# A change to a kernel

A Trainium2 kernel in Tile. Each change is traced through the code before it is run; then its result is given, and at the end why.

## The inputs

From the reference program:

~~~python
D_MODEL = 1024
BATCH = 1
SEQ = 256
DEPTH = 2
DEC_BATCH = 1
DEC_SEQ = 1024
PAST_LEN = 256
GRID_W = 64
POOL_WINDOWS = (2, 4, 8, 16)
N_POOL_GROUPS = len(POOL_WINDOWS)
POOL_WIDTH = D_MODEL // 4
POOL_GROUP = POOL_WIDTH // N_POOL_GROUPS
ATTN_WIDTH = D_MODEL // 2
N_HEADS = 4
V_DIM = ATTN_WIDTH // N_HEADS
QK_DIM = V_DIM // 2
Q_BLOCK = 128
ROPE_BASE = 10000.0
ROPE_AXIS_DIM = QK_DIM // 2
CHUNK = 128
SGU_WIDTH = D_MODEL // 4
SGU_GROUPS = 4
SGU_GROUP_DIM = SGU_WIDTH // SGU_GROUPS
QK_WIDTH = N_HEADS * 2 * QK_DIM
IN_WIDTH = POOL_WIDTH + 2 * QK_WIDTH + ATTN_WIDTH + 2 * SGU_WIDTH
MIX_WIDTH = POOL_WIDTH + ATTN_WIDTH + SGU_WIDTH
SPLITS = (POOL_WIDTH, POOL_WIDTH + QK_WIDTH, POOL_WIDTH + 2 * QK_WIDTH,
          POOL_WIDTH + 2 * QK_WIDTH + ATTN_WIDTH)
D_FF = -(-8 * D_MODEL // (3 * 256)) * 256
N_MOD = 6
EPS = 1e-6
kernel_name = "hybrid_pool_diffattn_sgu_prefix_dit_step"
~~~

The reference program's inputs, by name, type and shape:

~~~text
x_prompt: float32 [1, 256, 1024]
x_sample: float32 [1, 1024, 1024]
cache_k: float32 [1, 2, 256, 4, 128]
cache_v: float32 [1, 2, 256, 4, 128]
c: float32 [1, 1024]
c_ctx: float32 [1024]
norm1_g: float32 [2, 1024]
w_ada: float32 [2, 1024, 6144]
b_ada: float32 [2, 6144]
w_in: float32 [2, 1024, 2304]
w_pool: float32 [2, 4, 64, 64]
pool_scale: float32 [2, 256]
lam_q1: float32 [2, 64]
lam_k1: float32 [2, 64]
lam_q2: float32 [2, 64]
lam_k2: float32 [2, 64]
subln_g: float32 [2, 128]
sgu_norm_g: float32 [2, 256]
w_sgu: float32 [2, 4, 128, 128]
b_sgu: float32 [2, 4, 128]
w_out: float32 [2, 1024, 1024]
norm2_g: float32 [2, 1024]
w_ffn_in: float32 [2, 1024, 5632]
w_ffn_out: float32 [2, 2816, 1024]
final_g: float32 [1024]
~~~

## The kernel

This version passes the check below. Parts that the changes do not touch are left out, as marked.

~~~python
import math
from contextlib import ExitStack
import numpy as np
import concourse.bass as bass
import concourse.bacc as bacc
import concourse.tile as tile
from concourse import mybir
from concourse.bass_utils import run_bass_kernel_spmd
F32 = mybir.dt.float32
F32R = mybir.dt.float32r
AF = mybir.ActivationFunctionType
ALU = mybir.AluOpType
AX = mybir.AxisListType
PSUM = bass.MemoryType.PSUM
DRAM = bass.MemoryType.DRAM
P = 128
D = 1024
KD = D // P
DEPTH = 2
SEQ = 256
DEC = 1024
T = SEQ + DEC
PAST = 256
NH = 4
DFF = 2816
NF = DFF // P
NKEY = PAST + DEC
GRID_W = 64
EPS = 1e-6
CH = ((0, 256), (256, 512), (768, 512))
COND = (0, 1, 1)
WINDOWS = (2, 4, 8, 16)
PADW = 8 + SEQ + 8 + DEC + 8
PADO = (8, 8 + SEQ + 8, 8 + SEQ + 8 + 512)
SWAP = [(i + 16) % 32 for i in range(32)]
C_N1, C_N2, C_NF = 0, 16, 32
C_ADA, C_PS, C_SUB, C_BS = 40, 136, 140, 142
C_IW, C_RT = 150, 152
NCOL = 152 + 2 * 16
def build(tc, d):
    nc = tc.nc
    V, S, G, PE = nc.vector, nc.scalar, nc.gpsimd, nc.tensor
    top = ExitStack()
    cp = top.enter_context(tc.tile_pool(name="cp", bufs=1))
    sm = top.enter_context(tc.tile_pool(name="sm", bufs=2))
    wp = top.enter_context(tc.tile_pool(name="wp", bufs=1))
    actp = top.enter_context(tc.tile_pool(name="actp", bufs=1))
    psb = top.enter_context(tc.tile_pool(name="psb", bufs=2, space=PSUM))
    dr = top.enter_context(tc.tile_pool(name="dr", bufs=1, space=DRAM))
    top.enter_context(tc.manual_schedule(engines={mybir.EngineType.PE}))
    uid = [0]
    def nm(s):
        uid[0] += 1
        return f"{s}_{uid[0]}"
    def opened(stack, name, **kw):
        return stack.enter_context(tc.tile_pool(name=nm(name), bufs=1, reuse_waits="tile", **kw))
    def psum(tag="b", pool=None):
        return (pool or psb).tile([P, 512], F32, tag=tag, name=nm("ps"))
    condr = cp.tile([P, KD, 2], F32, name="condr")
    nc.sync.dma_start(condr, d["condT"])
    cols = cp.tile([P, NCOL], F32, name="cols")
    nc.scalar.dma_start(cols, d["cols"])
    ident = cp.tile([P, P], F32, name="ident")
    nc.scalar.dma_start(ident, d["ident"])
    misc = cp.tile([P, 10], F32, name="misc")
# ... lines 66 to 72 left out
    mods = [cp.tile([P, 48, 2], F32, name=f"mod{l}") for l in range(DEPTH)]
    A1 = [cp.tile([P, KD, 2], F32, name=f"A1_{l}") for l in range(DEPTH)]
    A2 = [cp.tile([P, KD, 2], F32, name=f"A2_{l}") for l in range(DEPTH)]
    KS = [dr.tile([2, NH, P, SEQ + NKEY], F32R, name=f"KS{l}") for l in range(DEPTH)]
    QS = [dr.tile([2, NH, P, T], F32R, name=f"QS{l}") for l in range(DEPTH)]
    VS = [dr.tile([T, NH * P], F32, name=f"VS{l}") for l in range(DEPTH)]
    MS = [dr.tile([2, 4, P, T], F32R, name=f"MS{l}") for l in range(DEPTH)]
    XS = dr.tile([D, T], F32, name="XS")
    def ld(dst, src):
        nc.sync.dma_start(dst.bitcast(F32), src.bitcast(F32))
    def raw_slab(src):
        raw = wp.tile([P, 1024], F32, tag="raw", bufs=2, name=nm("raw"))
        nc.sync.dma_start(raw, src)
        return raw
    def split(hi, lo, src):
        S.copy(hi, src)
        V.tensor_sub(lo, src, hi.bitcast(F32))
    def load_w(src):
        raw = raw_slab(src)
        w = wp.tile([P, 2, 1024], F32R, tag="w", bufs=4, name=nm("w"))
        split(w[:, 0], w[:, 1], raw)
        return w
    def mm3(ps, ops):
        n = 3 * len(ops)
        i = 0
        for wh, wl, xh, xl in ops:
            for a, b in ((wl, xh), (wh, xl), (wh, xh)):
                PE.matmul(ps, lhsT=a, rhs=b, start=(i == 0), stop=(i == n - 1))
                i += 1
    def wslice(w, k):
        return w[:, 0, k * P:(k + 1) * P], w[:, 1, k * P:(k + 1) * P]
    def proj(ps, w, h):
        mm3(ps, [wslice(w, k) + (h[:, 0, k], h[:, 1, k]) for k in range(KD)])
    def act_tiles(nme):
        return [actp.tile([P, 2, KD, n], F32R, tag=f"act{c}", name=nm(nme))
                for c, (t0, n) in enumerate(CH)]
    def rsqrt(r, t, v, eps, eps_col):
        S.activation(r, v, AF.Sqrt, bias=eps_col)
        V.reciprocal(r, r)
        V.scalar_tensor_tensor(t, in0=v, scalar=eps, in1=r, op0=ALU.add, op1=ALU.mult)
        V.scalar_tensor_tensor(t, in0=t, scalar=-0.5, in1=r, op0=ALU.mult, op1=ALU.mult)
        V.scalar_tensor_tensor(r, in0=t, scalar=1.5, in1=r, op0=ALU.add, op1=ALU.mult)
    scond = cp.tile([P, KD, 32], F32, name="scond")
    V.memset(scond, 0.0)
    S.activation(scond[:, :, 0:2], condr, AF.Silu)
    def ada_first(pool):
        ps = psum()
        for k in range(KD):
            for u in range(2):
                wt = pool.tile([P, 1024], F32, tag="adaw", bufs=5, name=nm("adaw"))
# ... lines 123 to 127 left out
        row = pool.tile([P, 512], F32, tag="nt", bufs=2, name=nm("adar"))
        S.copy(row, ps)
        pt = psb.tile([P, 4, 4, 32], F32, tag="b", name=nm("adat"))
# ... lines 131 to 136 left out
    def ada_cond(pool):
        condb = pool.tile([P, 2, D], F32, name=nm("condb"))
        nc.gpsimd.dma_start(condb, d["cond"].partition_broadcast(P))
        S.activation(condb, condb, AF.Silu)
        return condb
    def ada_row(l, j, condb, pool, tag):
        wt = raw_slab(d["w_adaT"][l, j])
        junk = pool.tile([P, 512], F32, tag=tag, bufs=2, name=nm("adaj"))
        for q in range(2):
            acc = cols[:, C_ADA + l * 48 + j:C_ADA + l * 48 + j + 1]
            for u in range(2):
                o = mods[l][:, j, q:q + 1]
                V.tensor_tensor_reduce(
                    out=junk, in0=wt[:, u * 512:(u + 1) * 512], in1=condb[:, q, u * 512:(u + 1) * 512],
                    scale=1.0, scalar=acc, op0=ALU.mult, op1=ALU.add, accum_out=o)
                acc = o
    def gain(dst, l, col, g0):
        for q in range(2):
            V.scalar_tensor_tensor(
                dst[:, :, q], in0=mods[l][:, g0:g0 + KD, q], scalar=1.0,
                in1=cols[:, col:col + KD], op0=ALU.add, op1=ALU.mult)
    class Norm:
        def __init__(self, pool, acc, x, c):
            self.pool, self.x, self.c, self.n = pool, x, c, CH[c][1]
            self.acc = acc
        def sq(self, k, eng):
            if k == 0:
                S.activation(self.acc, self.x[:, 0], AF.Square)
            else:
                t = self.pool.tile([P, 512], F32, tag="nt", bufs=2, name=nm("nsq"))[:, :self.n]
                S.activation(t, self.x[:, k], AF.Square)
                eng.tensor_add(self.acc, self.acc, t)
        def sqs(self):
            for k in range(KD):
                self.sq(k, V if k % 2 else G)
        def stat(self):
            nt = self.n // P
            st = psb.tile([P, 4, 2], F32, tag="b", name=nm("nst"))
            for i in range(nt):
                PE.matmul(st[:, i], lhsT=self.acc[:, i * P:(i + 1) * P], rhs=ones_d, start=True, stop=True)
            self.rs = sm.tile([P, 4], F32, tag="nrs", name=nm("nrs"))
            t = sm.tile([P, 4], F32, tag="nrt", name=nm("nrt"))
            rsqrt(self.rs[:, :nt], t[:, :nt], st[:, :nt, 0], EPS, epst)
        def rows(self):
            self.rb = psum()[:, :self.n]
            for i in range(self.n // P):
                PE.transpose(self.rb[:, i * P:(i + 1) * P], self.rs[:, i:i + 1].to_broadcast([P, P]), ident)
        def mod(self, h, l, Ag, sh0):
            self.rows()
            q = COND[self.c]
            for k in range(KD):
                t = self.pool.tile([P, 512], F32, tag="nt", bufs=2, name=nm("nt"))[:, :self.n]
                V.scalar_tensor_tensor(t, in0=self.x[:, k], scalar=Ag[l][:, k, q:q + 1], in1=self.rb,
                                       op0=ALU.mult, op1=ALU.mult)
                sh = mods[l][:, sh0 + k, q:q + 1]
                S.activation(h[:, 0, k], t, AF.Identity, bias=sh)
                V.scalar_tensor_tensor(h[:, 1, k], in0=t, scalar=sh, in1=h[:, 0, k].bitcast(F32),
                                       op0=ALU.add, op1=ALU.subtract)
    def norms(pool, xs, bufs=3):
        acc = pool.tile([P, 2, T], F32, tag="ft", bufs=bufs, name=nm("nacc"))
        return [Norm(pool, acc[:, 0, t0:t0 + n], xs[c], c) for c, (t0, n) in enumerate(CH)]
    def lam_setup(pool, l):
        lamv = pool.tile([P, 320], F32, tag="wsr", name=nm("lamv"))
        nc.gpsimd.dma_start(lamv[:, :256], d["lamv"][l].partition_broadcast(P))
        e = sm.tile([P, 2], F32, tag="le", name=nm("le"))
        for i in range(2):
            b = 2 * i * 64
            V.tensor_tensor_reduce(out=lamv[:, 256:], in0=lamv[:, b:b + 64], in1=lamv[:, b + 64:b + 128],
                                   scale=1.0, scalar=0.0, op0=ALU.mult, op1=ALU.add,
                                   accum_out=e[:, i:i + 1])
        S.activation(e, e, AF.Exp)
        li = 0.8 - 0.6 * math.exp(-0.3 * l)
        t = sm.tile([P, 1], F32, tag="lt", name=nm("lt"))
        V.tensor_sub(t, e[:, 0:1], e[:, 1:2])
        V.tensor_scalar(nlam[l], t, li, -1.0, op0=ALU.add, op1=ALU.mult)
        V.tensor_scalar_mul(subg[l], cols[:, C_SUB + l:C_SUB + l + 1], 1.0 - li)
    def scores(ps, kb, aq, m, q0, nkey):
        for o in range(0, nkey, 512):
            n = min(512, nkey - o)
            for p in range(2):
                PE.matmul(ps[:, o:o + n], lhsT=aq[:, m, q0:q0 + P], rhs=kb[m][1 - p][:, o:o + n],
                          start=(p == 0), stop=(p == 1))
    def row_max(ps, st, m, nkey):
        V.reduce_max(st[:, m:m + 1], ps[:, :nkey], axis=AX.X, negate=True)
    def row_exp(E, ps, st, m, nkey):
        S.activation(E, ps[:, :nkey], AF.Exp, bias=st[:, m:m + 1], accum_out=st[:, 2 + m:3 + m])
    def combine(l, E, st):
        c = sm.tile([P, 2], F32, tag="ac", name=nm("ac"))
        V.reciprocal(c[:, 0:1], st[:, 3:4])
        V.scalar_tensor_tensor(c[:, 1:2], in0=st[:, 2:3], scalar=nlam[l], in1=c[:, 0:1],
                               op0=ALU.mult, op1=ALU.mult)
        V.scalar_tensor_tensor(E[0], in0=E[1], scalar=c[:, 1:2], in1=E[0], op0=ALU.mult, op1=ALU.add)
    def flip(pool, E, b, nb, bufs=3):
        tp = psum()
        for i in range(nb):
            PE.transpose(tp[:, i * P:(i + 1) * P], E[0][:, (b + i) * P:(b + i + 1) * P], ident)
        pt = pool.tile([P, 512], F32, tag="pt", bufs=bufs, name=nm("pt"))
        S.copy(pt[:, :nb * P], tp[:, :nb * P])
        return pt
    def weigh(o, pt, vt, b, nb, nk):
        for i in range(nb):
            PE.matmul(o[:, :P], lhsT=vt(b + i), rhs=pt[:, i * P:(i + 1) * P],
                      start=(b + i == 0), stop=(b + i == nk - 1))
    def out_stat(pool, o, s1, var, bufs=2):
        ps = psb.tile([P, 8, 2], F32, tag="b", name=nm("ost"))
        for b in range(2):
            sq = pool.tile([P, 512], F32, tag="oy", bufs=bufs, name=nm("osq"))
            S.activation(sq, o[:, b * 512:(b + 1) * 512], AF.Square)
            for i in range(4):
                PE.matmul(ps[:, 4 * b + i], lhsT=sq[:, i * P:(i + 1) * P], rhs=ones_e,
                          start=True, stop=True)
        V.tensor_mul(var, s1, s1)
        V.scalar_tensor_tensor(var, in0=var, scalar=EPS, in1=ps[:, :, 0], op0=ALU.mult, op1=ALU.add)
    def out_norm(l, y, o, r):
        rb = psum()
        for i in range(4):
            PE.transpose(rb[:, i * P:(i + 1) * P], r[:, i:i + 1].to_broadcast([P, P]), ident)
        V.scalar_tensor_tensor(y, in0=o, scalar=subg[l], in1=rb, op0=ALU.mult, op1=ALU.mult)
    def load_x(pools, src):
        out = []
        for c, (t0, n) in enumerate(CH):
            x = pools[c].tile([P, KD, n], F32, name=nm("x"))
            out.append((x, lambda x=x, t0=t0, n=n: nc.sync.dma_start(
                x, src[:, t0:t0 + n].rearrange("(k p) t -> p k t", p=P))))
        return [o[0] for o in out], [o[1] for o in out]
# ... lines 262 to 269 left out
    gain(A1[0], 0, C_N1, KD)
    ns[0].stat()
    ns[0].mod(hs[0], 0, A1, 0)
    uvw = [load_w(d["w_vuv"][0, 1, j]) for j in range(4)]
# ... lines 274 to 278 left out
    for l in range(DEPTH):
# ... lines 280 to 282 left out
        def apsum():
            return pa.tile([P, 512], F32, tag="a", bufs=6, name=nm("pa"))
        def token_mm(w, c, i):
            ps = apsum()
            mm3(ps, [(hs[c][:, 0, k, i * P:(i + 1) * P], hs[c][:, 1, k, i * P:(i + 1) * P],
                      w[k // 2][:, 0, (k % 2) * 512:(k % 2 + 1) * 512],
                      w[k // 2][:, 1, (k % 2) * 512:(k % 2 + 1) * 512]) for k in range(KD)])
            return ps
        def hook():
            if hooks:
                hooks.pop(0)()
                if not hooks:
                    xp.close()
        uv = {}
        order = [(c, i) for c in range(2) for i in range(CH[c][1] // P)]
# ... lines 298 to 308 left out
        rows = list(range(2 * KD, 4 * KD)) if l == 0 else []
        def ada_some(n):
            for _ in range(min(n, len(rows))):
                ada_row(0, rows.pop(0), condb, ap, "vt")
        sgg = gp.tile([P, 256], F32, name=nm("sgg"))
        nc.gpsimd.dma_start(sgg, d["sgu_g"][l].partition_broadcast(P))
        wsr = gp.tile([P, 4, P], F32, tag="wsr", name=nm("wsr"))
        nc.gpsimd.dma_start(wsr, d["w_sgu"][l])
        wsg = gp.tile([P, 2, 4, P], F32R, name=nm("wsg"))
        split(wsg[:, 0], wsg[:, 1], wsr)
        def stage(c, j, hl):
            t0, n = CH[c]
            for i in range(2):
                nc.gpsimd.dma_start(MS[l][i, j, :, t0:t0 + n], hl[:, i])
        gl, vn, vh = {}, {}, {}
        def uv_tile(c, i):
            if i == 0:
                gl[c] = gp.tile([P, 4, 512], F32, tag="gl", bufs=2, name=nm("gl"))
            ps = uv.pop((c, i)) if (c, i) in uv else token_mm(uvw, c, i)
            S.activation(gl[c][:, i], ps, AF.Gelu_apprx_tanh)
        def sgu_norm(c):
            nt = CH[c][1] // P
            g = gl[c]
            mv = sm.tile([P, 4, 2], F32, tag="smv", name=nm("smv"))
            for i in range(nt):
                bs = sm.tile([P, 6], F32, tag="sbs", name=nm("sbs"))
                V.bn_stats(bs, g[:, i, 256:512])
                V.bn_aggr(mv[:, i], bs)
            rs = sm.tile([P, 4], F32, tag="srs", name=nm("srs"))
            rt = sm.tile([P, 4], F32, tag="srt", name=nm("srt"))
            rsqrt(rs[:, :nt], rt[:, :nt], mv[:, :nt, 1], EPS, epst)
            vn[c] = gp.tile([P, 4, 256], F32, tag="vn", name=nm("vn"))
            for i in range(nt):
                V.tensor_scalar(vn[c][:, i], g[:, i, 256:512], mv[:, i, 0:1], rs[:, i:i + 1],
                                op0=ALU.subtract, op1=ALU.mult)
                G.tensor_mul(vn[c][:, i], vn[c][:, i], sgg)
            vh[c] = gp.tile([P, 2, 4, 256], F32R, tag="vh", name=nm("vh"))
            split(vh[c][:, 0, :nt], vh[c][:, 1, :nt], vn[c][:, :nt])
        def sgu_mix(c):
            nt = CH[c][1] // P
            for g in range(4):
                gs = slice(g * 64, (g + 1) * 64)
                ps = apsum().rearrange("p (a b) -> p a b", b=64)[:, :nt]
                mm3(ps, [(wsg[:, 0, g], wsg[:, 1, g], vh[c][:, 0, :nt, gs], vh[c][:, 1, :nt, gs])])
                V.scalar_tensor_tensor(vn[c][:, :nt, gs], in0=ps,
                                       scalar=cols[:, C_BS + l * 4 + g:C_BS + l * 4 + g + 1],
                                       in1=gl[c][:, :nt, gs], op0=ALU.add, op1=ALU.mult)
        def sgu_out(c):
            n = CH[c][1]
            for j in range(2):
                ps = apsum()
                for i in range(n // P):
                    PE.transpose(ps[:, i * P:(i + 1) * P], vn[c][:, i, j * P:(j + 1) * P], ident)
                ev = ap.tile([P, 2, 512], F32R, tag="ev", bufs=2, name=nm("ev"))[:, :, :n]
                split(ev[:, 0], ev[:, 1], ps[:, :n])
                stage(c, 2 + j, ev)
        px, psa, psb_ = {}, {}, {}
        def pool_proj(j, w, c):
            if c == 0:
                px[j] = pp.tile([P, PADW], F32, tag="xpd", name=nm("xpd"))
                G.memset(px[j], 0.0)
            ps = apsum()[:, :CH[c][1]]
            proj(ps, w, hs[c])
            S.copy(px[j][:, PADO[c]:PADO[c] + CH[c][1]], ps)
        halves = (slice(0, 64), slice(64, 128))
        def pool_sums(j):
            x = px[j]
            sa = psa[j] = pp.tile([P, PADW], F32, tag="sa", name=nm("sa"))
            sb = psb_[j] = pp.tile([P, PADW], F32, tag="sb", name=nm("sb"))
            V.tensor_add(sa[:, 1:PADW], x[:, 0:PADW - 1], x[:, 1:PADW])
            if j == 0:
                V.tensor_add(sb[64:, 2:PADW - 1], sa[64:, 1:PADW - 2], sa[64:, 3:PADW])
            else:
                V.tensor_add(sb[:, 2:PADW - 1], sa[:, 1:PADW - 2], sa[:, 3:PADW])
                V.tensor_add(sa[:, 4:PADW - 3], sb[:, 2:PADW - 5], sb[:, 6:PADW - 1])
                V.tensor_add(sb[64:, 8:PADW - 7], sa[64:, 4:PADW - 11], sa[64:, 12:PADW - 3])
            for half, s in zip(halves, (sa, sb)):
                rt = C_RT + j * 16
                for lo_, ln in ((PADO[0], SEQ), (PADO[1], DEC)):
                    V.tensor_mul(s[half, lo_:lo_ + 8], s[half, lo_:lo_ + 8], cols[half, rt:rt + 8])
                    V.tensor_mul(s[half, lo_ + ln - 8:lo_ + ln], s[half, lo_ + ln - 8:lo_ + ln],
                                 cols[half, rt + 8:rt + 16])
                V.scalar_tensor_tensor(s[half, 8:PADW - 8], in0=s[half, 8:PADW - 8],
                                       scalar=cols[half, C_IW + j:C_IW + j + 1],
                                       in1=x[half, 8:PADW - 8], op0=ALU.mult, op1=ALU.subtract)
        def pool_out(j, c):
            n = CH[c][1]
            scl = cols[:, C_PS + l * 2 + j:C_PS + l * 2 + j + 1]
            hl = ap.tile([P, 2, 512], F32R, tag="ev", bufs=2, name=nm("ph"))[:, :, :n]
            for half, s in zip(halves, (psa[j], psb_[j])):
                split(hl[half, 0], hl[half, 1], s[half, PADO[c]:PADO[c] + n])
            def fin():
                ps = apsum()[:, :n]
                mm3(ps, [(wpl[:, 0, j], wpl[:, 1, j], hl[:, 0], hl[:, 1])])
                ev = ap.tile([P, 2, 512], F32R, tag="ev", bufs=2, name=nm("ev"))[:, :, :n]
                S.mul(ev[:, 0], ps, scl)
                V.scalar_tensor_tensor(ev[:, 1], in0=ps, scalar=scl, in1=ev[:, 0].bitcast(F32),
                                       op0=ALU.mult, op1=ALU.subtract)
                stage(c, j, ev)
            return fin
        for i in range(2):
            uv_tile(0, i)
        sgu_norm(0)
        uv_tile(1, 0)
        uv_tile(1, 1)
        sgu_mix(0)
        uv_tile(1, 2)
        sgu_out(0)
        uv_tile(1, 3)
        ada_some(2)
        lam_setup(gp, l)
        wpr = gp.tile([P, 2, P], F32, tag="wsr", name=nm("wpr"))
        nc.gpsimd.dma_start(wpr, d["w_pool"][l])
        wpl = gp.tile([P, 2, 2, P], F32R, name=nm("wpl"))
        split(wpl[:, 0], wpl[:, 1], wpr)
        sgu_norm(1)
        uv_tile(2, 0)
        uv_tile(2, 1)
        sgu_mix(1)
        uv_tile(2, 2)
        sgu_out(1)
        uv_tile(2, 3)
        ada_some(2)
        sgu_norm(2)
        w = load_w(d["w_in"][l, 0])
        pool_proj(0, w, 0)
        pool_proj(0, w, 1)
        sgu_mix(2)
        pool_proj(0, w, 2)
        sgu_out(2)
        pool_sums(0)
        for h in range(NH):
            ckr = gp.tile([P, PAST], F32, tag="wsr", name=nm("ckr"))
            nc.gpsimd.dma_start(ckr, d["ckT"][l, h])
            ckh = gp.tile([P, 2, PAST], F32R, tag="ckh", name=nm("ckh"))
            split(ckh[:, 0], ckh[:, 1], ckr)
            for i in range(2):
                nc.gpsimd.dma_start(KS[l][i, h, :, SEQ:SEQ + PAST], ckh[:, i])
        w = load_w(d["w_in"][l, 1])
        fins = [pool_out(0, c) for c in range(1)]
        for c in range(3):
            pool_proj(1, w, c)
            fins.pop(0)()
            if c < 2:
                fins.append(pool_out(0, c + 1))
        pool_sums(1)
        ada_some(2)
        vw = [load_w(d["w_vuv"][l, 0, j]) for j in range(4)]
        nt_done = 0
        for c, (t0, n) in enumerate(CH):
            for i in range(n // P):
                ps = token_mm(vw, c, i)
                vt = ap.tile([P, 512], F32, tag="vt", bufs=2, name=nm("vt"))
                S.copy(vt, ps)
                nc.gpsimd.dma_start(VS[l][t0 + i * P:t0 + (i + 1) * P], vt)
                if c == 0:
                    nc.gpsimd.dma_start(d["nv"][l, i * P:(i + 1) * P], vt)
                if 3 <= nt_done < 6:
                    pool_out(1, nt_done - 3)()
                nt_done += 1
                ada_some(1)
        ada_some(len(rows))
        cs.close()
        sub.close()
# ... lines 473 to 475 left out
        cos = qp.tile([P, DEC], F32, name=nm("cos"))
        nc.sync.dma_start(cos, d["cos"])
        sin = qp.tile([P, DEC], F32, name=nm("sin"))
        nc.sync.dma_start(sin, d["sin"])
        def qk_evict(ps, h, c, isq):
            t0, n = CH[c]
            sc = 0.125 if isq else 1.0
            ev = ap.tile([P, 2, 512], F32R, tag="ev", bufs=2, name=nm("ev"))[:, :, :n]
            if c == 0:
                if not isq:
                    kr = ap.tile([P, 512], F32, tag="vt", bufs=2, name=nm("kr"))[:, :n]
                    S.copy(kr, ps)
                    nc.gpsimd.dma_start(d["nk"][l, h], kr)
                src = ps
            else:
                o = t0 - SEQ
                src = qp.tile([P, 512], F32, tag="qc", bufs=2, name=nm("qc"))
                V.tensor_mul(src, ps, cos[:, o:o + n])
                sh = qp.tile([P, 512], F32, tag="qs", bufs=2, name=nm("qs"))
                V.stream_shuffle(sh, ps, mask=SWAP)
                V.tensor_mul(sh, sh, sin[:, o:o + n])
                V.tensor_add(src, src, sh)
            S.mul(ev[:, 0], src, sc)
            V.scalar_tensor_tensor(ev[:, 1], in0=src, scalar=sc, in1=ev[:, 0].bitcast(F32),
                                   op0=ALU.mult, op1=ALU.subtract)
            for i in range(2):
                if isq:
                    nc.gpsimd.dma_start(QS[l][i, h, :, t0:t0 + n], ev[:, i])
                else:
                    k0 = 0 if c == 0 else PAST + t0
                    nc.gpsimd.dma_start(KS[l][i, h, :, k0:k0 + n], ev[:, i])
        def load_kb(pool, h, k0, n, tag, bufs):
            kb = []
            for m in range(2):
                row = []
                for i in range(2):
                    t = pool.tile([P, n], F32R, tag=tag, bufs=bufs, name=nm("kb"))
                    for r in range(2):
                        ld(t[r * 64:(r + 1) * 64], KS[l][i, h, m * 64:(m + 1) * 64, k0:k0 + n])
                    row.append(t)
                kb.append(row)
            return kb
        def load_q(h, t0):
            aq = kp.tile([P, 2, 256], F32R, tag="aq", bufs=2, name=nm("aq"))
            for m in range(2):
                for i in range(2):
                    ld(aq[i * 64:(i + 1) * 64, m], QS[l][i, h, m * 64:(m + 1) * 64, t0:t0 + 256])
            return aq
        o_ctx = op.tile([P, 1024], F32, tag="o", name=nm("o"))
        st_ctx = op.tile([P, 8, 4], F32, tag="st", name=nm("st"))
        var = op.tile([P, 2, NH, 8], F32, tag="var", name=nm("var"))
        rinv = op.tile([P, 2, NH, 8], F32, tag="rinv", name=nm("rinv"))
        def ctx_scores(h):
            kb = load_kb(qp, h, 0, SEQ, "kbp", 8)
            aq = load_q(h, 0)
            vp = qp.tile([P, 2, P], F32, tag="vp", bufs=2, name=nm("vp"))
            nc.sync.dma_start(vp, VS[l][0:SEQ, h * P:(h + 1) * P].rearrange("(a p) e -> p a e", p=P))
            Es = []
            for i in range(2):
                Et = qp.tile([P, 2, SEQ], F32, tag="E", bufs=3, name=nm("E"))
                E = [Et[:, m] for m in range(2)]
# ... lines 537 to 546 left out
        def ctx_pv(h, Es, vp):
            for i in range(2):
                pt = flip(qp, Es[i], 0, 2, 2)
                o = psum()
                weigh(o, pt, lambda a: vp[:, a], 0, 2, 2)
                q = 2 * h + i
                V.tensor_copy(o_ctx[:, q * P:(q + 1) * P], o[:, :P])
        def ctx_out(b):
            out_norm(l, o_ctx[:, b * 512:(b + 1) * 512], o_ctx[:, b * 512:(b + 1) * 512],
                     rinv[:, 0, 0, b * 4:b * 4 + 4])
        for isq in (False, True):
            ws = [load_w(d["w_in"][l, 2 + (0 if isq else 4) + h]) for h in range(NH)]
            pend = None
            for c, (t0, n) in enumerate(CH):
                for h in range(NH):
                    ps = apsum()[:, :n]
                    proj(ps, ws[h], hs[c])
                    qk_evict(ps, h, c, isq)
                    if isq and c == 1:
                        if h:
                            ctx_pv(h - 1, *pend)
                        pend = ctx_scores(h)
                    if isq and c == 2:
                        if h == 0:
                            ctx_pv(NH - 1, *pend)
                        if h == 1:
                            out_stat(qp, o_ctx, st_ctx[:, :, 2], var[:, 0, 0], 1)
                            t = sm.tile([P, 8], F32, tag="ort", name=nm("ort"))
# ... lines 575 to 579 left out
        bo = opened(ab, "bo")
        ph = ExitStack()
        bp = opened(ph, "bp")
        sps = opened(ph, "sps", space=PSUM)
        mix = act_tiles("mix")
# ... lines 585 to 587 left out
        var_s = var[:, 1]
        o_all = []
        man = ExitStack()
        man.enter_context(tc.manual_schedule())
        tiles = {}
        def tile_pv(j, stg):
            h, E, vt, o, st, i, nu = tiles[j]
            vg = lambda a: vt[a // 5][:, a % 5]
            if stg == "t0":
                nu["p0"] = flip(bp, E, 0, 4)
            if stg == "t1":
                nu["p1"] = flip(bp, E, 4, 4)
            if stg == "v0":
                nu["o"] = psum()
                weigh(nu["o"], nu["p0"], vg, 0, 4, 10)
            if stg == "t2":
                nu["p2"] = flip(bp, E, 8, 2)
            if stg == "v1":
                weigh(nu["o"], nu["p1"], vg, 4, 4, 10)
            if stg == "v2":
                weigh(nu["o"], nu["p2"], vg, 8, 2, 10)
                V.tensor_copy(o[:, i * P:(i + 1) * P], nu["o"][:, :P])
                if i == 7:
                    out_stat(bo, o, st[:, :, 2], var_s[:, h])
                del tiles[j]
        NQ = 8 * NH
        for j in range(NQ + 3):
            if j < NQ:
                h, i = divmod(j, 8)
                if i == 0:
                    kb = load_kb(kp, h, SEQ, NKEY, "kb", 5)
                    aq = load_q(h, SEQ)
                    vt = [bp.tile([P, 5, P], F32, tag="vt", bufs=3, name=nm("vt")) for _ in range(2)]
                    hc = slice(h * P, (h + 1) * P)
                    nc.sync.dma_start(vt[0][:, :2], d["cv"][l, :, hc].rearrange("(a p) e -> p a e", p=P))
                    nc.sync.dma_start(vt[0][:, 2:], VS[l][SEQ:SEQ + 3 * P, hc].rearrange("(a p) e -> p a e", p=P))
                    nc.sync.dma_start(vt[1], VS[l][SEQ + 3 * P:, hc].rearrange("(a p) e -> p a e", p=P))
                    o = bo.tile([P, 1024], F32, tag="o", bufs=NH - 1, name=nm("o")) if h < NH - 1 else \
                        op.tile([P, 1024], F32, tag="o", name=nm("o"))
                    st = bo.tile([P, 8, 4], F32, tag="st", bufs=2, name=nm("st"))
                    o_all.append(o)
                    if h == 0:
                        if True:
                            for c, (t0, n) in enumerate(CH):
                                for x in range(2):
                                    for y in range(4):
                                        ld(mix[c][:, x, (0, 1, 6, 7)[y]], MS[l][x, y, :, t0:t0 + n])
                elif i % 2 == 0:
                    aq = load_q(h, SEQ + i * P)
                E = [bp.tile([P, NKEY], F32, tag="E0", bufs=3, name=nm("E")), None]
                tiles[j] = (h, E, vt, o, st, i, {})
                S0 = sps.tile([P, 1536], F32, tag="S0", name=nm("S0"))
                scores(S0, kb, aq, 0, (i % 2) * P, NKEY)
                row_max(S0, st[:, i], 0, NKEY)
            if 0 <= j - 1 < NQ:
                pE, pst, pS1 = prev
                pE[1] = bp.tile([P, NKEY], F32, tag="E1", name=nm("E"))
                row_exp(pE[1], pS1, pst, 1, NKEY)
            if 0 <= j - 2 < NQ:
                tile_pv(j - 2, "t0")
            if 0 <= j - 3 < NQ:
                tile_pv(j - 3, "v2")
            if 0 <= j - 2 < NQ:
                tile_pv(j - 2, "t1")
            if j < NQ:
                row_exp(E[0], S0, st[:, i], 0, NKEY)
            if 0 <= j - 1 < NQ:
                combine(l, prev[0], prev[1])
            if j < NQ:
                S1 = sps.tile([P, 1536], F32, tag="S1", name=nm("S1"))
                scores(S1, kb, aq, 1, (i % 2) * P, NKEY)
                row_max(S1, st[:, i], 1, NKEY)
            if 0 <= j - 2 < NQ:
                for stg in ("v0", "t2", "v1"):
                    tile_pv(j - 2, stg)
            if j < NQ:
                prev = (E, st[:, i], S1)
# ... lines 665 to 673 left out
        def fpsum(n):
            return fps.tile([P, 512], F32, tag="f", bufs=6, name=nm("f"))[:, :n]
        def add_x(c, m, ps, g0):
            V.scalar_tensor_tensor(xs[c][:, m], in0=ps, scalar=mods[l][:, g0 + m, COND[c]:COND[c] + 1],
                                   in1=xs[c][:, m], op0=ALU.mult, op1=ALU.add)
        def w_out(c, m, w):
            ps = fpsum(CH[c][1])
            proj(ps, w, mix[c])
            add_x(c, m, ps, 2 * KD)
        ot = bo.tile([P, NH, 8], F32, tag="ot", name=nm("ot"))
        rsqrt(rinv[:, 1], ot, var_s, 0.0, zerot)
        def mix_out(c, h):
            b = c - 1
            y = bo.tile([P, 512], F32, tag="oy", bufs=2, name=nm("oy"))
            out_norm(l, y, o_all[h][:, b * 512:(b + 1) * 512], rinv[:, 1, h, b * 4:b * 4 + 4])
            split(mix[c][:, 0, 2 + h], mix[c][:, 1, 2 + h], y)
        ws = [load_w(d["w_out"][l, m]) for m in range(4)]
        for m in range(4):
            w_out(0, m, ws[m])
            mix_out(1 + m // 2, 2 * (m % 2))
            mix_out(1 + m // 2, 2 * (m % 2) + 1)
# ... lines 695 to 697 left out
        if l == 0:
            condb = ada_cond(opened(xp, "cb", side="right"))
            rows2 = [(0, j) for j in range(4 * KD, 6 * KD)] + [(1, j) for j in range(6 * KD)]
        def ada_next(n):
            for _ in range(min(n, len(rows2))):
                ada_row(*rows2.pop(0), condb, fp, "nt")
        for c in (1, 2):
            for m in range(4):
                w_out(c, m, ws[m])
                ada_next(1)
        ws = [load_w(d["w_out"][l, 4 + m]) for m in range(4)]
        ns = norms(fp, xs)
        h2 = act_tiles("h2")
        for c in range(3):
            for m in range(4):
                w_out(c, 4 + m, ws[m])
                if c == 0:
                    ns[c].sq(m, G)
                    ada_next(2)
                    if m == 3:
                        ns[c].sq(4, G)
                else:
                    ns[c].sq(2 * m, G)
                    ns[c].sq(2 * m + 1, V)
# ... lines 722 to 728 left out
                    if m == 2:
                        ns[c - 1].mod(h2[c - 1], l, A2, 3 * KD)
        hooks = [ns[2].stat, lambda: ns[2].mod(h2[2], l, A2, 3 * KD)]
        def gate_up(f, hooks=()):
            wg = load_w(d["w_fi"][l, f, 0])
            wu = load_w(d["w_fi"][l, f, 1])
            ft = fp.tile([P, 2, T], F32R, tag="ft", bufs=3, name=nm("ft"))
            for c, (t0, n) in enumerate(CH):
                pg = fpsum(n)
                proj(pg, wg, h2[c])
                pu = fpsum(n)
                proj(pu, wu, h2[c])
                sg = fp.tile([P, 512], F32, tag="nt", bufs=2, name=nm("sg"))[:, :n]
                S.activation(sg, pg, AF.Silu)
                V.tensor_mul(sg, sg, pu)
                split(ft[:, 0, t0:t0 + n], ft[:, 1, t0:t0 + n], sg)
                if hooks:
                    hooks.pop(0)()
            ada_next(3)
            return ft
        def ffn_out(f0, fts):
            ws = [load_w(d["w_fo"][l, (f0 + i) * P:(f0 + i + 1) * P]) for i in range(2)]
            last = f0 == NF - 2
            order = [(c, m) for c in range(3) for m in range(KD)] if last else \
                    [(c, m) for m in range(KD) for c in range(3)]
            if last:
                nn = norms(fp, xs)
                hn = act_tiles("h1") if l + 1 < DEPTH else None
            for c, m in order:
                t0, n = CH[c]
                ps = fpsum(n)
                mm3(ps, [wslice(ws[i], m) + (fts[i][:, 0, t0:t0 + n], fts[i][:, 1, t0:t0 + n])
                         for i in range(2)])
                add_x(c, m, ps, 5 * KD)
                if last:
                    nn[c].sq(m, V if m % 2 else G)
                    if c and m == 2:
                        nn[c - 1].stat()
                    if c and m == 4:
                        finish(nn[c - 1], hn)
            return (nn, hn) if last else None
        def finish(n, hn, l=l, fp=fp):
            t0, w = CH[n.c]
            if l + 1 < DEPTH:
                nc.gpsimd.dma_start(XS[:, t0:t0 + w].rearrange("(k p) t -> p k t", p=P), n.x)
                n.mod(hn[n.c], l + 1, A1, 0)
                return
            n.rows()
            for k in range(KD):
                t = fp.tile([P, 512], F32, tag="nt", bufs=2, name=nm("yo"))[:, :w]
                V.scalar_tensor_tensor(t, in0=n.x[:, k], scalar=cols[:, C_NF + k:C_NF + k + 1], in1=n.rb,
                                       op0=ALU.mult, op1=ALU.mult)
                nc.sync.dma_start(d["yT"][k * P:(k + 1) * P, t0:t0 + w], t)
# ... lines 782 to 790 left out
        nn, hn = ffn_out(NF - 2, fts)
        fs.close()
        if l + 1 < DEPTH:
            hs = hn
            uvw = [load_w(d["w_vuv"][l + 1, 1, j]) for j in range(4)]
            hooks = [nn[2].stat, lambda f=finish, n=nn[2], h=hn: f(n, h)]
        else:
            nn[2].stat()
            finish(nn[2], None)
            xp.close()
    top.close()
def rope_tables():
    n_rows = DEC // GRID_W
    rows = np.repeat(np.arange(n_rows), GRID_W).astype(np.float32)
    colsv = np.tile(np.arange(GRID_W), n_rows).astype(np.float32)
    inv = (1.0 / (10000.0 ** (np.arange(0, 32, 2, dtype=np.float32) / 32))).astype(np.float32)
    cos = np.zeros((P, DEC), np.float32)
    sin = np.zeros((P, DEC), np.float32)
    for p in range(P):
        r = p % 64
        pos = rows if r < 32 else colsv
        a = (pos * inv[r % 16]).astype(np.float32)
        cos[p] = np.cos(a)
        sin[p] = np.sin(a) * (-1.0 if (r % 32) < 16 else 1.0)
    return cos, sin
def pool_consts():
    iw = np.zeros((P, 2), np.float32)
    rt = np.zeros((P, 2, 16), np.float32)
    t = np.arange(SEQ)
    for g, w in enumerate(WINDOWS):
        cnt = np.clip(t + w - w // 2, 0, SEQ) - np.clip(t - w // 2, 0, SEQ)
        j, o = g // 2, (g % 2) * 64
        iw[o:o + 64, j] = 1.0 / w
        rt[o:o + 64, j, :8] = w / cnt[:8]
        rt[o:o + 64, j, 8:] = w / cnt[-8:]
    return iw, rt
# ... lines 827 to 835 left out
    def kt(w):
        w = w.reshape(DEPTH, KD, P, -1, P)
        return f(w.transpose(0, 3, 2, 1, 4).reshape(DEPTH, -1, P, D))
# ... lines 839 to 873 left out
OUTS = {"yT": (D, T), "nk": (DEPTH, NH, P, SEQ), "nv": (DEPTH, SEQ, NH * P)}
def kernel(**inputs):
# ... lines 876 to 878 left out
    for k, v in arrays.items():
        d[k] = nc.dram_tensor(k, v.shape, F32, kind="ExternalInput").ap()
    for k, s in OUTS.items():
        d[k] = nc.dram_tensor(k, s, F32, kind="ExternalOutput").ap()
# ... lines 883 to 892 left out
~~~

## The check

Each version is built for the chip and then run in the instruction-level simulator with its race detector on. The run must end, and the outputs must be finite and agree with the reference within bounds. A version can fail by a data race, a semaphore race, a deadlock, NaN or inf, wrong values, a read of memory that it has not written, or a refusal by the build. The simulator fills memory that was never written with NaN and refuses most reads of bytes that still belong to an earlier tile. Tile gives a tile its slot at its first write; tiles of one tag take their slots in the order in which the code first writes them, while other ready work may be reordered; a deadlock over slots is found when the kernel is built.

## Change 1, to the kernel above

~~~diff
--- before.py
+++ after.py
@@ -87,11 +87,30 @@
     def split(hi, lo, src):
         S.copy(hi, src)
         V.tensor_sub(lo, src, hi.bitcast(F32))
-    def load_w(src):
-        raw = raw_slab(src)
-        w = wp.tile([P, 2, 1024], F32R, tag="w", bufs=4, name=nm("w"))
-        split(w[:, 0], w[:, 1], raw)
-        return w
+    queue, ready = [], []
+    def want(l):
+        queue.extend(d["w_vuv"][l, 1, j] for j in range(4))
+        queue.extend(d["w_in"][l, j] for j in range(2))
+        queue.extend(d["w_vuv"][l, 0, j] for j in range(4))
+        queue.extend(d["w_in"][l, 6 + h] for h in range(NH))
+        queue.extend(d["w_in"][l, 2 + h] for h in range(NH))
+        queue.extend(d["w_out"][l, m] for m in range(8))
+        for f in range(NF + 1):
+            if f < NF:
+                queue.extend(d["w_fi"][l, f, i] for i in range(2))
+            if f >= 2 and f % 2 == 0:
+                queue.extend(d["w_fo"][l, (f - 2 + i) * P:(f - 1 + i) * P] for i in range(2))
+    def fetch(n):
+        while queue and len(ready) < n:
+            raw = raw_slab(queue.pop(0))
+            w = wp.tile([P, 2, 1024], F32R, tag="w", bufs=4, name=nm("w"))
+            split(w[:, 0], w[:, 1], raw)
+            ready.append(w)
+    def load_w(n):
+        fetch(4)
+        return [ready.pop(0) for _ in range(n)]
+    for l in range(DEPTH):
+        want(l)
     def mm3(ps, ops):
         n = 3 * len(ops)
         i = 0
@@ -210,8 +229,10 @@
         V.tensor_sub(t, e[:, 0:1], e[:, 1:2])
         V.tensor_scalar(nlam[l], t, li, -1.0, op0=ALU.add, op1=ALU.mult)
         V.tensor_scalar_mul(subg[l], cols[:, C_SUB + l:C_SUB + l + 1], 1.0 - li)
-    def scores(ps, kb, aq, m, q0, nkey):
+    def scores(ps, kb, aq, m, q0, nkey, mid=None):
         for o in range(0, nkey, 512):
+            if o == 1024 and mid:
+                mid()
             n = min(512, nkey - o)
             for p in range(2):
                 PE.matmul(ps[:, o:o + n], lhsT=aq[:, m, q0:q0 + P], rhs=kb[m][1 - p][:, o:o + n],
@@ -270,7 +291,7 @@
     gain(A1[0], 0, C_N1, KD)
     ns[0].stat()
     ns[0].mod(hs[0], 0, A1, 0)
-    uvw = [load_w(d["w_vuv"][0, 1, j]) for j in range(4)]
+    uvw = load_w(4)
     go[1]()
     go[2]()
     ns[1].sqs()
@@ -409,34 +430,34 @@
         for i in range(2):
             uv_tile(0, i)
         sgu_norm(0)
-        uv_tile(1, 0)
-        uv_tile(1, 1)
-        sgu_mix(0)
-        uv_tile(1, 2)
-        sgu_out(0)
-        uv_tile(1, 3)
-        ada_some(2)
+        for i in range(4):
+            uv_tile(1, i)
         lam_setup(gp, l)
         wpr = gp.tile([P, 2, P], F32, tag="wsr", name=nm("wpr"))
         nc.gpsimd.dma_start(wpr, d["w_pool"][l])
         wpl = gp.tile([P, 2, 2, P], F32R, name=nm("wpl"))
         split(wpl[:, 0], wpl[:, 1], wpr)
-        sgu_norm(1)
+        sgu_mix(0)
         uv_tile(2, 0)
         uv_tile(2, 1)
+        sgu_out(0)
+        sgu_norm(1)
+        uv_tile(2, 2)
+        uv_tile(2, 3)
         sgu_mix(1)
-        uv_tile(2, 2)
-        sgu_out(1)
-        uv_tile(2, 3)
-        ada_some(2)
-        sgu_norm(2)
-        w = load_w(d["w_in"][l, 0])
+        w = load_w(1)[0]
         pool_proj(0, w, 0)
         pool_proj(0, w, 1)
+        sgu_out(1)
+        sgu_norm(2)
+        pool_proj(0, w, 2)
+        pool_sums(0)
+        ada_some(1)
+        w = load_w(1)[0]
+        pool_proj(1, w, 0)
+        pool_proj(1, w, 1)
         sgu_mix(2)
-        pool_proj(0, w, 2)
-        sgu_out(2)
-        pool_sums(0)
+        ada_some(1)
         for h in range(NH):
             ckr = gp.tile([P, PAST], F32, tag="wsr", name=nm("ckr"))
             nc.gpsimd.dma_start(ckr, d["ckT"][l, h])
@@ -444,16 +465,9 @@
             split(ckh[:, 0], ckh[:, 1], ckr)
             for i in range(2):
                 nc.gpsimd.dma_start(KS[l][i, h, :, SEQ:SEQ + PAST], ckh[:, i])
-        w = load_w(d["w_in"][l, 1])
-        fins = [pool_out(0, c) for c in range(1)]
-        for c in range(3):
-            pool_proj(1, w, c)
-            fins.pop(0)()
-            if c < 2:
-                fins.append(pool_out(0, c + 1))
-        pool_sums(1)
-        ada_some(2)
-        vw = [load_w(d["w_vuv"][l, 0, j]) for j in range(4)]
+        pool_proj(1, w, 2)
+        sgu_out(2)
+        vw = load_w(4)
         nt_done = 0
         for c, (t0, n) in enumerate(CH):
             for i in range(n // P):
@@ -463,8 +477,18 @@
                 nc.gpsimd.dma_start(VS[l][t0 + i * P:t0 + (i + 1) * P], vt)
                 if c == 0:
                     nc.gpsimd.dma_start(d["nv"][l, i * P:(i + 1) * P], vt)
-                if 3 <= nt_done < 6:
-                    pool_out(1, nt_done - 3)()
+                if nt_done < 6:
+                    if nt_done >= 1 and nt_done <= 3:
+                        fin()
+                    if nt_done < 3:
+                        fin = pool_out(0, nt_done)
+                    if nt_done == 3:
+                        pool_sums(1)
+                if nt_done >= 6:
+                    if nt_done >= 7:
+                        fin()
+                    if nt_done < 9:
+                        fin = pool_out(1, nt_done - 6)
                 nt_done += 1
                 ada_some(1)
         ada_some(len(rows))
@@ -555,12 +579,14 @@
             out_norm(l, o_ctx[:, b * 512:(b + 1) * 512], o_ctx[:, b * 512:(b + 1) * 512],
                      rinv[:, 0, 0, b * 4:b * 4 + 4])
         for isq in (False, True):
-            ws = [load_w(d["w_in"][l, 2 + (0 if isq else 4) + h]) for h in range(NH)]
+            ws = load_w(4)
             pend = None
             for c, (t0, n) in enumerate(CH):
                 for h in range(NH):
                     ps = apsum()[:, :n]
                     proj(ps, ws[h], hs[c])
+                    if c == 2:
+                        fetch(h + 1)
                     qk_evict(ps, h, c, isq)
                     if isq and c == 1:
                         if h:
@@ -590,33 +616,54 @@
         man = ExitStack()
         man.enter_context(tc.manual_schedule())
         tiles = {}
-        def tile_pv(j, stg):
-            h, E, vt, o, st, i, nu = tiles[j]
-            vg = lambda a: vt[a // 5][:, a % 5]
-            if stg == "t0":
-                nu["p0"] = flip(bp, E, 0, 4)
-            if stg == "t1":
-                nu["p1"] = flip(bp, E, 4, 4)
-            if stg == "v0":
-                nu["o"] = psum()
-                weigh(nu["o"], nu["p0"], vg, 0, 4, 10)
-            if stg == "t2":
-                nu["p2"] = flip(bp, E, 8, 2)
-            if stg == "v1":
-                weigh(nu["o"], nu["p1"], vg, 4, 4, 10)
-            if stg == "v2":
-                weigh(nu["o"], nu["p2"], vg, 8, 2, 10)
-                V.tensor_copy(o[:, i * P:(i + 1) * P], nu["o"][:, :P])
+        def piece(j, stg):
+            if j not in tiles:
+                return
+            T_ = tiles[j]
+            vg = lambda a: T_["vt"][a // 5][:, a % 5]
+            i, st = T_["i"], T_["st"][:, T_["i"]]
+            if stg[0] == "t":
+                b = int(stg[1])
+                T_["tp", b] = psum()
+                for x in range(min(4, 10 - 4 * b)):
+                    PE.transpose(T_["tp", b][:, x * P:(x + 1) * P],
+                                 T_["E"][0][:, (4 * b + x) * P:(4 * b + x + 1) * P], ident)
+            elif stg[0] == "c" and stg != "comb":
+                b = int(stg[1])
+                n = min(4, 10 - 4 * b) * P
+                T_["pt", b] = bp.tile([P, 512], F32, tag="pt", bufs=3, name=nm("pt"))
+                S.copy(T_["pt", b][:, :n], T_["tp", b][:, :n])
+            elif stg[0] == "v":
+                b = int(stg[1])
+                if b == 0:
+                    T_["po"] = psum()
+                weigh(T_["po"], T_["pt", b], vg, 4 * b, min(4, 10 - 4 * b), 10)
+            elif stg == "out":
+                S.copy(T_["o"][:, i * P:(i + 1) * P], T_["po"][:, :P])
                 if i == 7:
-                    out_stat(bo, o, st[:, :, 2], var_s[:, h])
+                    out_stat(bo, T_["o"], T_["st"][:, :, 2], var_s[:, T_["h"]])
                 del tiles[j]
+            elif stg[0] == "s":
+                m = int(stg[1])
+                T_["S", m] = sps.tile([P, 1536], F32, tag=stg, name=nm("S"))
+                scores(T_["S", m], T_["kb"], T_["aq"], m, (i % 2) * P, NKEY,
+                       (lambda: piece(j - 2, "t1")) if m == 1 else None)
+            elif stg[0] == "m":
+                row_max(T_["S", int(stg[1])], st, int(stg[1]), NKEY)
+            elif stg[0] == "e":
+                m = int(stg[1])
+                T_["E"].append(bp.tile([P, NKEY], F32, tag=f"E{m}", bufs=3 - 2 * m, name=nm("E")))
+                row_exp(T_["E"][m], T_["S", m], st, m, NKEY)
+            elif stg == "comb":
+                combine(l, T_["E"], st)
         NQ = 8 * NH
+        mix_ld = [(c, y) for c in range(3) for y in range(4)]
         for j in range(NQ + 3):
             if j < NQ:
                 h, i = divmod(j, 8)
                 if i == 0:
+                    aq = load_q(h, SEQ)
                     kb = load_kb(kp, h, SEQ, NKEY, "kb", 5)
-                    aq = load_q(h, SEQ)
                     vt = [bp.tile([P, 5, P], F32, tag="vt", bufs=3, name=nm("vt")) for _ in range(2)]
                     hc = slice(h * P, (h + 1) * P)
                     nc.sync.dma_start(vt[0][:, :2], d["cv"][l, :, hc].rearrange("(a p) e -> p a e", p=P))
@@ -626,42 +673,34 @@
                         op.tile([P, 1024], F32, tag="o", name=nm("o"))
                     st = bo.tile([P, 8, 4], F32, tag="st", bufs=2, name=nm("st"))
                     o_all.append(o)
-                    if h == 0:
-                        if True:
-                            for c, (t0, n) in enumerate(CH):
-                                for x in range(2):
-                                    for y in range(4):
-                                        ld(mix[c][:, x, (0, 1, 6, 7)[y]], MS[l][x, y, :, t0:t0 + n])
                 elif i % 2 == 0:
                     aq = load_q(h, SEQ + i * P)
-                E = [bp.tile([P, NKEY], F32, tag="E0", bufs=3, name=nm("E")), None]
-                tiles[j] = (h, E, vt, o, st, i, {})
-                S0 = sps.tile([P, 1536], F32, tag="S0", name=nm("S0"))
-                scores(S0, kb, aq, 0, (i % 2) * P, NKEY)
-                row_max(S0, st[:, i], 0, NKEY)
-            if 0 <= j - 1 < NQ:
-                pE, pst, pS1 = prev
-                pE[1] = bp.tile([P, NKEY], F32, tag="E1", name=nm("E"))
-                row_exp(pE[1], pS1, pst, 1, NKEY)
-            if 0 <= j - 2 < NQ:
-                tile_pv(j - 2, "t0")
-            if 0 <= j - 3 < NQ:
-                tile_pv(j - 3, "v2")
-            if 0 <= j - 2 < NQ:
-                tile_pv(j - 2, "t1")
+                elif j > 1 and mix_ld:
+                    for _ in range(2):
+                        c, y = mix_ld.pop(0)
+                        t0, n = CH[c]
+                        for x in range(2):
+                            ld(mix[c][:, x, (0, 1, 6, 7)[y]], MS[l][x, y, :, t0:t0 + n])
+                tiles[j] = dict(h=h, i=i, kb=kb, aq=aq, vt=vt, o=o, st=st, E=[])
+            piece(j, "s0")
+            piece(j, "m0")
+            piece(j - 1, "e1")
+            piece(j - 3, "v2")
+            piece(j - 3, "out")
+            piece(j - 2, "t0")
+            piece(j - 2, "c0")
+            piece(j - 1, "comb")
             if j < NQ:
-                row_exp(E[0], S0, st[:, i], 0, NKEY)
-            if 0 <= j - 1 < NQ:
-                combine(l, prev[0], prev[1])
-            if j < NQ:
-                S1 = sps.tile([P, 1536], F32, tag="S1", name=nm("S1"))
-                scores(S1, kb, aq, 1, (i % 2) * P, NKEY)
-                row_max(S1, st[:, i], 1, NKEY)
-            if 0 <= j - 2 < NQ:
-                for stg in ("v0", "t2", "v1"):
-                    tile_pv(j - 2, stg)
-            if j < NQ:
-                prev = (E, st[:, i], S1)
+                piece(j, "s1")
+            else:
+                piece(j - 2, "t1")
+            piece(j - 2, "c1")
+            piece(j, "e0")
+            piece(j, "m1")
+            piece(j - 2, "v0")
+            piece(j - 2, "t2")
+            piece(j - 2, "c2")
+            piece(j - 2, "v1")
         man.close()
         ph.close()
         kx.close()
@@ -687,7 +726,7 @@
             y = bo.tile([P, 512], F32, tag="oy", bufs=2, name=nm("oy"))
             out_norm(l, y, o_all[h][:, b * 512:(b + 1) * 512], rinv[:, 1, h, b * 4:b * 4 + 4])
             split(mix[c][:, 0, 2 + h], mix[c][:, 1, 2 + h], y)
-        ws = [load_w(d["w_out"][l, m]) for m in range(4)]
+        ws = load_w(4)
         for m in range(4):
             w_out(0, m, ws[m])
             mix_out(1 + m // 2, 2 * (m % 2))
@@ -704,16 +743,19 @@
         for c in (1, 2):
             for m in range(4):
                 w_out(c, m, ws[m])
+                if c == 2:
+                    fetch(m + 1)
                 ada_next(1)
-        ws = [load_w(d["w_out"][l, 4 + m]) for m in range(4)]
+        ws = load_w(4)
         ns = norms(fp, xs)
         h2 = act_tiles("h2")
         for c in range(3):
             for m in range(4):
                 w_out(c, 4 + m, ws[m])
+                if c == 2:
+                    fetch(m + 1)
                 if c == 0:
                     ns[c].sq(m, G)
-                    ada_next(2)
                     if m == 3:
                         ns[c].sq(4, G)
                 else:
@@ -730,8 +772,7 @@
                         ns[c - 1].mod(h2[c - 1], l, A2, 3 * KD)
         hooks = [ns[2].stat, lambda: ns[2].mod(h2[2], l, A2, 3 * KD)]
         def gate_up(f, hooks=()):
-            wg = load_w(d["w_fi"][l, f, 0])
-            wu = load_w(d["w_fi"][l, f, 1])
+            wg, wu = load_w(2)
             ft = fp.tile([P, 2, T], F32R, tag="ft", bufs=3, name=nm("ft"))
             for c, (t0, n) in enumerate(CH):
                 pg = fpsum(n)
@@ -744,12 +785,13 @@
                 split(ft[:, 0, t0:t0 + n], ft[:, 1, t0:t0 + n], sg)
                 if hooks:
                     hooks.pop(0)()
-            ada_next(3)
+                ada_next(1)
             return ft
         def ffn_out(f0, fts):
-            ws = [load_w(d["w_fo"][l, (f0 + i) * P:(f0 + i + 1) * P]) for i in range(2)]
+            ws = load_w(2)
             last = f0 == NF - 2
-            order = [(c, m) for c in range(3) for m in range(KD)] if last else \
+            seq = (0, 1, 2) if l + 1 < DEPTH else (1, 2, 0)
+            order = [(c, m) for c in seq for m in range(KD)] if last else \
                     [(c, m) for m in range(KD) for c in range(3)]
             if last:
                 nn = norms(fp, xs)
@@ -762,10 +804,10 @@
                 add_x(c, m, ps, 5 * KD)
                 if last:
                     nn[c].sq(m, V if m % 2 else G)
-                    if c and m == 2:
-                        nn[c - 1].stat()
-                    if c and m == 4:
-                        finish(nn[c - 1], hn)
+                    if c != seq[0] and m == 2:
+                        nn[seq[seq.index(c) - 1]].stat()
+                    if c != seq[0] and m == 4:
+                        finish(nn[seq[seq.index(c) - 1]], hn)
             return (nn, hn) if last else None
         def finish(n, hn, l=l, fp=fp):
             t0, w = CH[n.c]
@@ -792,11 +834,11 @@
         fs.close()
         if l + 1 < DEPTH:
             hs = hn
-            uvw = [load_w(d["w_vuv"][l + 1, 1, j]) for j in range(4)]
+            uvw = load_w(4)
             hooks = [nn[2].stat, lambda f=finish, n=nn[2], h=hn: f(n, h)]
         else:
-            nn[2].stat()
-            finish(nn[2], None)
+            nn[0].stat()
+            finish(nn[0], None)
             xp.close()
     top.close()
 def rope_tables():
~~~

### Trace

1. The diff in order.
 - `load_w(src)` becomes `queue`/`ready`, `want`, `fetch(n)`, `load_w(n)`; tags `raw` (2 slots) and `w` (4 slots).
 - `scores` gains `mid`.
 - `uvw = load_w(4)`.
 - The SGU, pool and V part is reordered; tags `gl`, `vn`, `vh`, `xpd`, `sa`, `sb`, `ev`, `wsr`, PSUM `a`.
 - The q/k loop calls `fetch(h + 1)` at `c == 2`.
 - Attention is rewritten as `piece`; PSUM `s0`, `s1` and `b`, SBUF `E0`, `E1`, `pt`; the output copy moves to ScalarE and the mix loads are spread out.
 - The w_out loops prefetch, and `ada_next(2)` is dropped there.
 - `gate_up` calls `ada_next(1)` three times.
 - The final chunk order is `seq`.

2. Does the queue deliver each weight to its user? The old index was `2 + (0 if isq else 4) + h` with isq False first, so slabs 6..9 come first and then 2..5. `want` appends `6 + h` before `2 + h`. The order uvw 4, w_in 0 and 1, vuv 4, k 4, q 4, w_out 8 equals the order of the printed calls. In `want`, f=2 gives fi[2] and then fo[0], fo[1]; f=22 gives fo[20], fo[21]. That suits gate_up 0, 1, 2, ffn_out(0), 3, 4, ffn_out(2), with ffn_out(20) last. The loop that calls them is left out; three `ft` slots and the printed final `ffn_out(NF - 2, fts)` fit this. Nothing printed contradicts it.

3. Can `w` run out of its four slots? `fetch(4)` wants four ready tiles, so every tile popped before must be dead in PE program order.
 - First `load_w(1)`: uvw was last used by `uv_tile(2, 3)`, which precedes it. Ready becomes w_in0, w_in1, vuv0, vuv1, and one is popped.
 - Second `load_w(1)`: one fetch takes w_in0's slot, last read by `pool_proj(0, w, 2)`, which is earlier.
 - `vw = load_w(4)`: one fetch takes w_in1's slot, last read by `pool_proj(1, w, 2)`, just above.
 - k: all four vw slots are dead. At `c == 2`, `fetch(h + 1)` follows `proj(ps, ws[h], hs[c])`, the last use of ws[h]. After isq True, ready holds w_out 0..3 throughout attention.
 - w_out: `fetch(m + 1)` follows the `c == 2` use of ws[m], both times.
 - gate_up(1) refills two slots from gate_up(0). ffn_out(20) refills from gate_up(21) with the next layer's vuv, and the last two come after ffn_out is done.
 No later reader holds a slot that an earlier fetch needs. `raw` slots free at the split, so an `ada_row` slab queues behind without a cycle.

4. SGU order.
 - `gl` has two slots. `uv_tile(2, 0)` claims gl[0]'s, whose last reader `sgu_mix(0)` is above it.
 - `vn` has one. `sgu_norm(1)` follows `sgu_out(0)`, and `sgu_norm(2)` follows `sgu_out(1)`.
 - `vh` has one. `sgu_norm(1)` follows `sgu_mix(0)`, and `sgu_norm(2)` follows `sgu_mix(1)`.
 - `wsr` passes from lamv to wpr to ckr in code order, each consumed before the next.
 The left-out prefill can hold at most the six (c, i) of `order`; the six `uv_tile` calls for c=0 and 1 drain them before `sgu_mix(0)` asks for a bank.

5. Pool order. `xpd`, `sa`, `sb` have one slot each. `px[1]` is cleared after `pool_sums(0)`, the last reader of px[0]. `pool_out(0, 2)` runs at nt_done 2, and `pool_sums(1)` claims sa and sb at 3. Trips: 0 out(0,0); 1 fin, out(0,1); 2 fin, out(0,2); 3 fin, sums(1); 6 out(1,0); 7 and 8 fin and out; 9 fin. Ten token tiles give 0..9, so every fin runs. Between a `pool_out` and its fin no other `ev` is claimed, so hl and ev fit the two slots.

6. Attention banks: s0 and s1 take 3 banks each (1536 × 4 B = 6 KiB), and psb takes two, so eight. For a middle j, PE runs s0(j), v2(j-3), t0(j-2), s1(j) with t1(j-2) before its third chunk, v0, t2, v1. ACT runs e1(j-1), out(j-3), c0, c1, e0(j), c2. DVE runs m0(j), comb(j-1), m1(j).
 Tag `b`: out(j-3) frees po before t0; tp0 and tp1 take the two slots; c0 and c1 free them; po and tp2 take them; c2 frees tp2. At most two are live. The ost tile at i == 7 comes after v2 while tp2 is already copied, and its DVE reader precedes comb.

7. Does the in-order schedule close a cycle? s1(j) needs e1(j-1), earlier on ACT. e1(j-1) needs m1(j-1) of the previous trip. e0(j) sits behind c1, which needs t1 inside s1(j); s1(j) does not need e0(j). s0(j+1) needs e0(j). `E1` with `bufs=3 - 2 * m` = 1: comb(j-2) ran in trip j-1. `E0` = 3: j, j-1 and j-2 are live, and t2(j-3) is done. `pt` = 3: c2(j-2) needs v2(j-3), earlier in trip j. No cycle.

8. Which E is read by t1 in `mid`? `E` gets E0 at e0(j), then E1 at e1 in the next trip. comb(j-2) ran in trip j-1 before t0(j-2), so E[0] is combined. `mid` fires once, at o == 1024 of 1280. For j = 32 and 33 the else branch calls t1. At j = 34, v2(31) and out(31) finish; missing keys return at once. The transposes go to a `b` bank between two score banks, so no open accumulation is touched.

9. Sync queue. vt has three slots, so head h+1's vt[1] waits for v1(8h+7), which PE runs in trip 8h+9. Loads that PE needs before then, aq and kb, are issued ahead; the next aq belongs to trip 8h+10. At j=9 a mix load stands behind vt[1], and nothing in attention reads mix. kb was last read in trip 8h+7. Mix loads run at j = 3, 5, 7, 9, 11, 13, two pairs each: 12 pairs, all of `mix_ld`.

10. `out` is `S.copy` from PSUM to SBUF. The Trainium skill's PSUM page lets ScalarE read any dtype there, so the operand is legal.

11. Are mods written before use? The w_out loops still give 8 rows, j = 32..39, which is what a gain for A2 at 4*KD needs. The dropped 8 rows were j = 40..47, read by `add_x(c, m, ps, 5 * KD)`. Three gate_ups now give 9 rows before ffn_out(0) in the order of step 2. All 64 rows need 8 + 56, done during gate_up(18). The A1[1] gain is in left-out lines: its scale rows 8..15 of layer 1 finish at 32 rows, during gate_up(7). That stays unresolved but has slack before the end of the layer.

12. Last layer: `seq` is (1, 2, 0). nn[1] finishes within c=2, nn[2] within c=0, and nn[0] after the loop. `sq(0)` starts each acc slice. The acc claims the third `ft` slot beside fts 20 and 21. Layer 0 keeps (0, 1, 2), with nn[2] in the hooks.

13. Weighing: no printed line gives a cycle, an unwritten read or a wrong weight. The riskiest access is the layer-0 gate rows at 5*KD, closed by nine `ada_next(1)` calls ahead of ffn_out(0); next is the tight `b` rotation, closed by out(j-3) before t0(j-2). The residue is the unseen FFN loop and the A1[1] gain. The forecast is a pass.

Verdict before the run: it passes the check (chance of passing: 77 in 100).

### Result

The version passed the check.

## Why change 1 passed

A near version deadlocked:

~~~text
DeadlockException: Deadlock detected!
Tile w_205_1178 (needed by I-1179, InstTensorCopy from kernel.py::88) is waiting for a slot of tag 'w' of pool 'wp' (bufs=4); all of that tag's slots are held by w_154_850, w_177_1008, w_201_1168, w_203_1173.
Tile raw_211_1220 (needed by I-1221, InstDMACopy from kernel.py::85) is waiting for a slot of tag 'raw' of pool 'wp' (bufs=2); all of that tag's slots are held by raw_204_1176, raw_206_1181.
Tile pa_248_1496 (needed by I-1497, InstMatmult from kernel.py::117) is waiting for a slot of tag 'a' of pool 'pa_69' (bufs=6); all of that tag's slots are held by pa_213_1227, pa_220_1277, pa_227_1326, pa_235_1386, pa_239_1421, pa_243_1456.
[cut]
~~~

From that version to this one:

~~~diff
--- before.py
+++ after.py
@@ -101,10 +101,12 @@
             if f >= 2 and f % 2 == 0:
                 queue.extend(d["w_fo"][l, (f - 2 + i) * P:(f - 1 + i) * P] for i in range(2))
-    def load_w(n, ahead=2):
-        while queue and len(ready) < n + ahead:
+    def fetch(n):
+        while queue and len(ready) < n:
             raw = raw_slab(queue.pop(0))
             w = wp.tile([P, 2, 1024], F32R, tag="w", bufs=4, name=nm("w"))
             split(w[:, 0], w[:, 1], raw)
             ready.append(w)
+    def load_w(n):
+        fetch(4)
         return [ready.pop(0) for _ in range(n)]
     for l in range(DEPTH):
@@ -290,5 +292,5 @@
     ns[0].stat()
     ns[0].mod(hs[0], 0, A1, 0)
-    uvw = load_w(4, 0)
+    uvw = load_w(4)
     go[1]()
     go[2]()
@@ -578,5 +580,5 @@
                      rinv[:, 0, 0, b * 4:b * 4 + 4])
         for isq in (False, True):
-            ws = load_w(4, 0 if isq else 2)
+            ws = load_w(4)
             pend = None
             for c, (t0, n) in enumerate(CH):
@@ -584,4 +586,6 @@
                     ps = apsum()[:, :n]
                     proj(ps, ws[h], hs[c])
+                    if c == 2:
+                        fetch(h + 1)
                     qk_evict(ps, h, c, isq)
                     if isq and c == 1:
@@ -740,4 +744,6 @@
             for m in range(4):
                 w_out(c, m, ws[m])
+                if c == 2:
+                    fetch(m + 1)
                 ada_next(1)
         ws = load_w(4)
@@ -747,4 +753,6 @@
             for m in range(4):
                 w_out(c, 4 + m, ws[m])
+                if c == 2:
+                    fetch(m + 1)
                 if c == 0:
                     ns[c].sq(m, G)
@@ -827,5 +835,5 @@
         if l + 1 < DEPTH:
             hs = hn
-            uvw = load_w(4, 0)
+            uvw = load_w(4)
             hooks = [nn[2].stat, lambda f=finish, n=nn[2], h=hn: f(n, h)]
         else:
~~~

The tightest place is `vw = load_w(4)` in layer 0. The new `load_w` calls `fetch(4)`, bounded by `len(ready) < n`, so ready tiles never exceed the four `w` slots. When each tile is filled, the popped tile whose slot it takes has its last matmul earlier in PE's manual order.

In the near version, `len(ready) < n + ahead` made that call bring `ready` to six tiles, two held over and four new. Counting the `nm` ids (inferred; the message gives only names), w_154, w_177, w_201 and w_203 are the four V slabs, while w_205 and w_207 are the first two k slabs. w_205 needs a slot that only later `token_mm` calls release. The splits for w_205 and w_207 therefore keep raw_204 and raw_206, the only two `raw` slots.

raw_211 is the first `ada_row` slab of that loop. Its junk tile uses tag `vt`, ahead of trip 1's V copy. By first-write order that copy waits (read from the code; the printed part of the message does not name `vt`), so trips 1 to 6 keep their six `pa` banks, pa_213 to pa_243. pa_248, trip 7, stops PE, and the V slabs are never released. The deciding rule, slots handed out in first-write order, is Tile's; the three waits come from the message.

On a chip. No chip run of this version is shown, and a pass in the simulator leaves that open.

The trace in hindsight. The forecast was right. Step 3 decided it: it tested each fetch against the last PE reader, including `vw = load_w(4)`, and saw that `raw` frees at the split. It did not trace the further link that joins the `raw` and `a` waits of the near version's message, the `vt` tag shared by the V copies and `ada_row`'s junk; that link is read from the code, since the printed part of the message does not name `vt`.

Step 2 rested on the left-out FFN loop and step 11 on the left-out A1[1] gain; step 4 only bounded the unseen prefill. The passing run settles these doubts for the simulator. The recount agrees: 64 rows are 8 + 56, finished in gate_up(18), and 12 mix pairs take six odd trips.

To carry over. When weight loads become a prefetch queue, compare ready tiles plus tiles still to be read with the tag's slots at each call, then follow a stalled load through the staging tag and every other tag its users share.
